# A change to a kernel

A Trainium2 kernel in raw Bass. Each change is traced through the code before it is run; then its result is given, and at the end why.

## The inputs

From the reference program:

~~~python
D_MODEL = 1024
BATCH = 1
SEQ = 512
DEPTH = 1
HEAD_DIM = 64
A_HEADS = 8
A_KV_HEADS = 2
IDX_HEADS = 8
IDX_DIM = 64
TOPK_MAX = 256
B_HEADS = 8
B_KV_HEADS = 2
WINDOW = 128
Q_BLOCK = 128
D_FF = 4 * D_MODEL
ROPE_THETA = 10000.0
RMS_EPS = 1e-6
LN_EPS = 1e-6
A_Q = A_HEADS * HEAD_DIM
A_KV = A_KV_HEADS * HEAD_DIM
IDX_Q = IDX_HEADS * IDX_DIM
B_Q = B_HEADS * HEAD_DIM
B_KV = B_KV_HEADS * HEAD_DIM
SPLIT_SIZES = (A_Q, A_KV, A_KV, IDX_Q, IDX_DIM, IDX_HEADS, B_Q, B_KV, B_KV, D_MODEL, D_MODEL)
D_IN = sum(SPLIT_SIZES)
GLA_HEADS = 4
GLA_DK = 64
GLA_DV = 128
GLA_KEY_W = GLA_HEADS * GLA_DK
GLA_VAL_W = GLA_HEADS * GLA_DV
GLA_GATE_RANK = 16
GLA_GATE_NORMALIZER = 16.0
GLA_CHUNK = 64
POOL_GROUPS = 4
POOL_WINDOWS = (2, 4, 8, 16)
POOL_W = D_MODEL // 2
POOL_GW = POOL_W // POOL_GROUPS
IN_WIDTHS = (GLA_KEY_W, GLA_KEY_W, GLA_VAL_W, GLA_VAL_W, GLA_GATE_RANK, POOL_W, D_MODEL, D_MODEL)
D_IN_2 = sum(IN_WIDTHS)
N_GROUPS = 4
EXPERTS_PER_GROUP = 8
TOP_K_IN_GROUP = 2
def setup_inputs(seed=0):
    out = dict(first_inputs(seed))
    for name, value in second_inputs(seed + 1).items():
        if name != "x":
            out[name + "_2"] = value
    return out
def setup_inputs(seed=0):
    import zlib
    import numpy as np
    out = dict(_drawn_inputs(seed))
    spreads = {}
    factors = {'idx_k_norm_b': 3.016,
     'sinks': 6.735,
     'b_router_group_2': 2.918,
     'b_router_expert_2': 4.677}
    for name, (base, spread) in spreads.items():
        noise = np.random.default_rng([zlib.crc32(name.encode()), seed]).standard_normal(out[name].shape)
        drawn = base * np.exp(spread * noise) if base else spread * noise
        out[name] = __import__('jax').numpy.asarray(drawn.astype(out[name].dtype))
    for name, factor in factors.items():
        out[name] = (out[name] * factor).astype(out[name].dtype)
    return out
~~~

## The kernel

This version passes the check below. Parts that the changes do not touch are left out, as marked.

~~~python
from contextlib import ExitStack
import concourse.bass as bass
from concourse import mybir
F32 = mybir.dt.float32
F32R = mybir.dt.float32r
I32 = mybir.dt.int32
ALU = mybir.AluOpType
ACT = mybir.ActivationFunctionType
AX = mybir.AxisListType.X
P = 128
L = 512
D = 1024
NT, NK = L // P, D // P
HD, HEADS, REP = 64, 8, 4
# ... lines 15 to 17 left out
DV, GH, CHUNK = 128, 4, 64
NCH = L // CHUNK
WINDOWS = (2, 4, 8, 16)
NG, EPG, NE, DE = 4, 8, 32, 256
ROWS = 64
PAIRS = NE // 2
OVER = 16
COLS = PAIRS + OVER
# ... lines 26 to 28 left out
UNITS_E = PAIRS + 1
LAST_E = UNITS_E - 1
def column(q):
    return q if q < EXTRA_AT else PAIRS if q == EXTRA_AT else q - 1
# ... lines 33 to 36 left out
QUARTERS_E = [(g, slice(k, k + 4)) for g in range(2) for k in (0, 4)]
# ... lines 38 to 41 left out
SKIP = 1 << 20
# ... lines 43 to 47 left out
CONST_COLS = {}
_at = 0
for _name, _n in (("ident", P), ("before", P), ("causal", P), ("earlier", P), ("pair_causal", P),
                  ("cos", L), ("sin", L), ("cos_tok", NT * 32), ("sin_tok", NT * 32),
                  ("inv_count", 4 * 16), ("iota", P), ("down4", NG), ("down8", EPG), ("row_id", 2 * NT)):
# ... lines 53 to 55 left out
RING = 4
# ... lines 57 to 93 left out
    before, after = (min(ROUNDS, -(-ROUNDS * s // (PAIRS_A - GROUP))) for s in (step, step + 1))
# ... lines 95 to 152 left out
def gated_blocks(nc, A, out):
    sems, stack = {}, ExitStack()
    def S(name):
        if name not in sems:
            sems[name] = stack.enter_context(nc.semaphore(name))
        return sems[name]
    with stack:
# ... lines 160 to 186 left out
        def const(name, rows=P):
            a, b = CONST_COLS[name]
            return con[0:rows, a:b]
        ident = const("ident")
# ... lines 191 to 195 left out
        wr, brt, route_end = lay(route_at, ("wr", [P, NK, NG + NE]), ("brt", [P, NG + NE]))
# ... lines 197 to 248 left out
        picks, at_row, placed, prod, cmp_, temps_end = lay(
            b_at + words([P, X_BUFS, D]), ("picks", [P, 2, NT * NE]), ("at_row", [P, 2 * NT, ROWS]),
            ("placed", [P, 2 * NT, 3, NE]), ("prod", [P, 2, NT * NE]), ("cmp", [P, NE, 7]))
# ... lines 252 to 257 left out
        tabi, over_n, steps64, over_at, _ = lay(low_at + words([P, 2, NK, P]) + words([P, 2, DE]),
                                       ("tabi", [P, 2, COLS], I32), ("over_n", [1, 32], I32), ("steps64", [P, 8]),
                                       ("over_at", [P, 2], I32))
        slotv = place("slotv", [P, 2, COLS], route_at)
        gfin = place("gfin", [P, D], base + 4 * CONST_COLS["cos"][0])
        lg, gw, vals, pos, pos_q, over_v, _ = lay(
            base + 4 * CONST_COLS["cos_tok"][0], ("lg", [P, NT, NG + NE]), ("gw", [P, 16, NT]),
# ... lines 265 to 268 left out
        hot = place("hot", [P, NT, P], base + 4 * CONST_COLS["before"][0])
        assert max(end1, end2, end3) <= nc.sbuf_usable_end
        bank = [stack.enter_context(nc.psum_tensor(f"bank{i}", [P, L], F32)) for i in range(RING)]
        side = [stack.enter_context(nc.psum_tensor(f"side{i}", [P, L], F32)) for i in range(4)]
# ... lines 273 to 307 left out
        def _(sp):
# ... lines 309 to 311 left out
            def load_chunk(c, wait, *views):
                if wait is not None:
# ... lines 314 to 358 left out
            for q in range(QUARTERS):
                load_group(C_MLP + 2 * NK * q, NK, w_up_v, D * q)
                if q == 0:
# ... lines 362 to 367 left out
                    sp.dma_start(wr[:, :, 0:NG], A["w_router_group_2"][0].rearrange("(k p) g -> p k g", p=P),
                                 allow_slow_non_contiguous=True).then_inc(S("route_in"), 16)
                    sp.dma_start(brt[:, 0:NG], A["b_router_group_2"][0].partition_broadcast(P)).then_inc(S("route_in"), 16)
                    sp.dma_start(brt[:, NG:], A["b_router_expert_2"][0].rearrange("g e -> (g e)").partition_broadcast(P))                      .then_inc(S("route_in"), 16)
                sp.dma_start(wr[:, :, NG + EPG * q:NG + EPG * (q + 1)],
# ... lines 373 to 382 left out
            def load_gate_up(n, e, loaded, halves=(0, 1)):
                at_ = slice(e, e + 1) if isinstance(e, int) else bass.ds(e, 1)
# ... lines 385 to 388 left out
            def load_down(n, e, loaded):
                at_ = slice(e, e + 1) if isinstance(e, int) else bass.ds(e, 1)
                sp.dma_start(dn[n][:, :, :].rearrange("p (o j) n -> p o (j n)", o=1), wd_v[:, at_, :])\
                  .then_inc(loaded, 16)
            def gate_up(n):
                if expert_at(n) is not None:
# ... lines 395 to 399 left out
            def down(n):
                load_down(n % D_BUFS, extra[0] if expert_at(n) is None else expert_at(n), S(f"down_in{n % D_BUFS}"))
# ... lines 402 to 470 left out
            for i in range(NT):
                sp.wait_ge(S("final_out"), i + 1)
                sp.dma_start(out[i * P:(i + 1) * P, :], y2[:, i, 1, :]).then_inc(S("stored"), 16)
            sp.wait_ge(S("stored"), 16 * NT)
        @block.gpsimd
        def _(pool):
            def second_part(slot, wait):
                pool.wait_ge(hi_made, wait)
                for n in range(PIECES):
                    at = slice(n * D // PIECES, (n + 1) * D // PIECES)
                    ins = nc.gpsimd.tensor_tensor(wlo[:, slot, at], raw[:, slot, at], whi[:, slot, at].bitcast(F32),
                                                  ALU.subtract)
                ins.then_inc(lo_made, 1)
            with pool.Fori(0, N_CHUNKS // RING) as i:
                for u in range(RING):
# ... lines 486 to 495 stand in the diff
            def scatter(n, slots, done):
                pool.indirect_dma_start(y2_rows, bass.IndirectOffsetOnAxis(ap=slots, axis=0), ye[:, n, :], None,
                                        bounds_check=slot_bound, oob_is_err=False).then_inc(done, 16)
            for q in range(X_BUFS):
                gather(q, tabi[:, 1, column(q):column(q) + 1], S(f"gathered{q}"))
            pool.wait_ge(S("slots_ready"), 1)
            pool.wait_ge(S("y_zeroed"), 16 * 2 * NT)
            over = None
            for q in range(LAST_E):
                pool.wait_ge(S("y_made"), q + 1)
                scatter(q % 2, tabi[:, 0, column(q):column(q) + 1], S(f"scattered{q % 2}"))
                n = q + X_BUFS
                if n < UNITS_E:
                    if n == EXTRA_AT:
                        pool.wait_ge(S("over_listed"), 1)
                    gather(n % X_BUFS, tabi[:, 1, column(n):column(n) + 1], S(f"gathered{n % X_BUFS}"))
                elif over is None:
                    over = over_count(pool)
            def overflow(i):
                pool.wait_ge(S("over_free"), i)
                nc.gpsimd.tensor_copy(over_at[:, 1:2], tabi[:, 1, bass.ds(i + PAIRS, 1)]).then_inc(S("over_rows_set"), 1)
                pool.wait_ge(S("slots_ready"), 1)
# ... lines 518 to 520 left out
                nc.gpsimd.tensor_copy(over_at[:, 0:1], tabi[:, 0, bass.ds(i + PAIRS, 1)]).then_inc(S("over_slots_set"), 1)
                pool.wait_ge(S("slots_ready"), 1)
# ... lines 523 to 528 left out
        def x_t_of(k):
            return bank[k - 3] if k in X_IN_BANKS else side_of(("x_t", k))
        def side_of(name):
            return side[jobs.at[name] % 4]
        def out_bank(c):
            return bank[c % 2 if C_UNITS <= c < C_BR else c % RING]
        def tail_bank(i, n):
            return (side[0], side[1], side[2], side[3], bank[0], bank[1], bank[2], bank[3])[2 * i + n]
# ... lines 537 to 549 left out
        def _(act):
# ... lines 551 to 559 left out
            def split_first(stage, hi, k, src, gain):
                ins = a(hi[:, k, :], src, ACT.Copy) if gain is None else \
                    a(hi[:, k, :], src, ACT.Copy, scale=gain[:, k:k + 1])
                ins.then_inc(S("first_parts"), 1)
            def squares(n, src, gain=None, of="sq_made", added="sum_added"):
                if n >= 2:
                    act.wait_ge(S(added), n - 1)
                ins = a(sq[:, n % 2, :], src, ACT.Square) if gain is None else \
                    a(sq[:, n % 2, :], src, ACT.Square, scale=gain)
                ins.then_inc(S(of), 1)
            def guess(src, n, dst=None, width=D, tmp=None, preload=True):
                dst = rs[:, :] if dst is None else dst
                tmp = nt0[:, :] if tmp is None else tmp
# ... lines 573 to 575 left out
                chain(a(dst, tmp, ACT.Exp, scale=-0.5), S("guess_made"))
# ... lines 577 to 588 left out
            chain(a(all_gains, bank[0][:, 0:row], ACT.Copy), S("gains_set"))
# ... lines 590 to 657 left out
            for s in range(STEPS):
# ... lines 659 to 669 left out
                if s < PAIRS_A:
                    b, qt, k0, nk, j = unit(s)
                    act.wait_ge(S("logits_made"), s + 1)
                    for half in range(2):
                        t, h = pbuf[:, 2 * (s % 2) + half, 0:nk * P], j + 4 * half
                        a(t, t, ACT.Exp, bias=nm[:, s // GROUP, h:h + 1],
# ... lines 676 to 678 left out
                if s % GROUP == 1 and 5 <= s <= GROUP * NT + 1:
                    g = s // GROUP - 1
                    act.wait_ge(S("sinks_shifted"), g + 1)
                    a(es[:, g, :], es[:, g, :], ACT.Exp).then_inc(S("sinks_exp"), 1)
                if s % GROUP == GROUP - 1 and s >= 2 * GROUP - 1:
# ... lines 684 to 687 left out
                    a(att[:, k:k + 4, qt * P:(qt + 1) * P], bank[2 + g % 2][:, :].rearrange("p (f q) -> p f q", q=P),
# ... lines 689 to 696 left out
            def mix_parts(first, stage, hi, gates=None):
                for m in range(NK):
                    if gates is not None:
# ... lines 700 to 740 left out
            for j in range(2):
                wait_freed(act, ("z", j))
                chain(a(az[:, j, :], zs[:, j, :], ACT.Abs))
                chain(a(az[:, j, :], az[:, j, :], ACT.Exp, scale=-1.0))
# ... lines 745 to 747 left out
            for j in range(2):
                act.wait_ge(S("decay_summed"), j + 1)
                a(az[:, j, :], cs[:, j, :], ACT.Exp, scale=1.0 / 16.0).then_inc(S("decays"), 1)
                a(zs[:, j, :], cs[:, j, :], ACT.Exp, scale=-1.0 / 16.0).then_inc(S("decays"), 1)
            for j in range(2):
                act.wait_ge(S("decay_left"), j + 1)
                a(cs[:, j, :], cs[:, j, :], ACT.Exp, scale=1.0 / 16.0).then_inc(S("decays"), 1)
# ... lines 755 to 806 left out
                act.wait_ge(S("x_turned"), m + 1)
                if m >= 2:
                    act.wait_ge(S(f"x_stored{m % 2}"), 16 * (m // 2))
                a(x_out[:, m % 2, :, :].rearrange("p i f -> p (i f)"), side[1 + m % 2][:, :], ACT.Copy, scale=0.5)\
                    .then_inc(S("x_rows_made"), 1)
                act.wait_ge(S("x_rows_made"), m + 1)
                act.dma_start(x_rows.rearrange("(i p) f -> p i f", p=P)[:, :, m * P:(m + 1) * P], x_out[:, m % 2, :, :])\
                    .then_inc(S(f"x_stored{m % 2}"), 16)
            for m in range(NK):
                first_part(C_OUT2 + m + AHEAD)
                if m:
                    rows_out(m - 1)
                act.wait_ge(chunk_freed, C_OUT2 + m + 1)
                squares(m, xT[:, m, :], None, "sq4_made", "sum4_added")
            nc.scalar.preload_act_table_set("natural_log_exp_and_others")
            act.wait_ge(S("sums_full"), 1)
# ... lines 823 to 829 stand in the diff
            act.wait_ge(S("values_listed"), 1)
            over = None
            def silu_and_turned(q):
                j, p = q % 2, column(q)
                if q < LAST_E:
                    act.wait_ge(S("gate_up_done"), q + 1)
                else:
                    act.wait_ge(S("last_gates_done"), 1)
                a(hid[:, j, :].rearrange("s (j q) -> s q j", j=2), bank[j][:, 0:DE].rearrange("s (q j) -> s q j", j=2),
                  ACT.Silu, scale=slotv[:, 0, p:p + 1]).then_inc(S("silu_made"), 1)
                act.wait_ge(S("hid_turned"), q + 1)
                a(hidT[:, j, :], side[2][:, 0:DE], ACT.Copy).then_inc(S("hid_t_made"), 1)
            for q in range(LAST_E):
                if q == EXTRA_AT:
                    act.wait_ge(S("over_listed"), 1)
                silu_and_turned(q)
                if q == EXTRA_AT:
                    over = over_count(act)
            def overflow(i):
                act.wait_ge(S("over_gate_up_done"), i)
                nc.scalar.copy(over_v[:, 0:1], slotv[:, 0, bass.ds(i + PAIRS, 1)]).then_inc(S("over_scale_set"), 1)
                act.wait_ge(S("over_scale_set"), i)
                a(hid[:, 1, :].rearrange("s (j q) -> s q j", j=2), bank[1][:, 0:DE].rearrange("s (q j) -> s q j", j=2),
# ... lines 853 to 858 left out
            for n in range(NT):
                act.wait_ge(S("final_sum"), n + 1)
                chain(a(xe[:, n % X_BUFS, :], y2[:, n, 0, :], ACT.Square, accum_out=gw[:, 12, n:n + 1]))
                guess(gw[:, 12, n:n + 1], 10 + n, gw[:, 13, n:n + 1], D, gw[:, 14, n:n + 1], False)
        @block.vector
        def _(dve):
# ... lines 865 to 867 left out
            def refine(src, dst=None, width=D, tmp=None, tmp2=None, freed=None, made=None):
                dst = rs[:, :] if dst is None else dst
                tmp = nt0[:, :] if tmp is None else tmp
                tmp2 = ssum[:, :] if tmp2 is None else tmp2
# ... lines 872 to 877 left out
            def second(stage, hi, lo, k, src, gain, before=0):
                dve.wait_ge(S("first_parts"), STAGE_AT[stage] + before + k + 1)
                first = hi[:, k, :].bitcast(F32)
                if gain is None:
# ... lines 882 to 885 left out
            def add_squares(n, m, total=None, made="sq_made", added="sum_added"):
                total = ssum if total is None else total
# ... lines 888 to 913 left out
            chain(v.tensor_tensor(const("cos"), const("cos"), rs[:, :], ALU.mult))
            chain(v.tensor_tensor(const("sin"), const("sin"), rs[:, :], ALU.mult))
            def take(c, dst, by=None):
                dve.wait_ge(chunk_done, c + 1)
                chain(v.tensor_tensor(dst, out_bank(c)[0:dst.shape[0], :], (rs[:, :] if by is None else by)[0:dst.shape[0], :],
                                      ALU.mult), chunk_freed)
            def rope(c, to):
                r = ROPED.index(c)
                dve.wait_ge(S("rot_made"), r + 1)
                chain(v.tensor_tensor(rt1[:, :], out_bank(c)[:, :], const("cos"), ALU.mult), chunk_freed)
                chain(v.tensor_tensor(rot[:, r % 2, :], rot[:, r % 2, :], const("sin"), ALU.mult))
# ... lines 925 to 942 left out
            for n, op in ((0, ALU.mult), (1, ALU.add)):
                chain(v.tensor_tensor(ikn[:, :, :], ikn[:, :, :],
                                      lnwb[:, n, :].unsqueeze(1).broadcast_to([P, NT, HD]), op))
            cos_t, sin_t = (const(n).rearrange("p (t f) -> p t f", f=32) for n in ("cos_tok", "sin_tok"))
# ... lines 947 to 969 left out
            for n in range(SCORES):
# ... lines 971 to 980 left out
                if h == HEADS - 1:
                    own = score[:, qt - 1, qt * P:w]
                    chain(v.tensor_tensor(own, own, const("causal"), ALU.add))
# ... lines 984 to 998 left out
            for s in range(STEPS):
# ... lines 1000 to 1002 left out
                if s < PAIRS_A:
                    b, qt, k0, nk, j = unit(s)
                    g = s // GROUP
                    if qt == 0:
                        bias = const("causal")
# ... lines 1008 to 1030 left out
                if s % GROUP == 2 and s >= GROUP + 2:
# ... lines 1032 to 1036 left out
                    chain(v.reciprocal(mx[:, g, :], den[:, g, :]))
# ... lines 1038 to 1040 left out
                    chain(v.tensor_tensor(o_n[:, g % 2, :].rearrange("p (h d) -> p h d", d=HD),
                                          bank[2 + g % 2][:, :].rearrange("p (h d) -> p h d", d=HD),
                                          mx[:, g, :].unsqueeze(2).broadcast_to([P, HEADS, HD]), ALU.mult),
# ... lines 1044 to 1073 left out
            for q in range(QUARTERS):
# ... lines 1075 to 1083 left out
                if q == 1:
                    dve.wait_ge(S("small2_in"), 16 * 6)
                    chain(v.tensor_tensor(wlow[:, :, :], wlow[:, :, :], g_fin1.unsqueeze(2).broadcast_to([P, NK, 32]), ALU.mult),
# ... lines 1087 to 1128 left out
            for j in range(2):
# ... lines 1130 to 1135 left out
                chain(v.tensor_tensor(by_chunk(cs[:, j, :]), top8[:, 0, :].unsqueeze(2).broadcast_to([P, NCH, CHUNK]),
# ... lines 1137 to 1145 left out
            inv = const("inv_count")
# ... lines 1147 to 1187 left out
            for h in range(GH):
                wait_job(dve, ("scores", h))
                chain(v.tensor_tensor(scT[:, h, :].rearrange("p (j t) -> p j t", t=P),
                                      side_of(("scores", h))[:, :].rearrange("p (j t) -> p j t", t=P),
                                      const("pair_causal").unsqueeze(1).broadcast_to([P, NT, P]), ALU.mult), freed)
# ... lines 1193 to 1220 left out
            dve.wait_ge(S("route_in"), 16 * (NG + 3))
            chain(v.tensor_tensor(wr[:, :, :], wr[:, :, :], g_n2.unsqueeze(2).broadcast_to([P, NK, NG + NE]), ALU.mult),
# ... lines 1223 to 1225 left out
            chain(v.tensor_copy(earlier_r[:, :], const("earlier")))
            chain(v.tensor_scalar(picks_r[:, NT, :], const("iota")[:, 0:NE], 0.0, None, ALU.mult))
            chain(v.tensor_scalar(steps64[:, :], const("iota")[:, 0:8], float(ROWS), float(ROWS), ALU.mult, ALU.add))
            chain(v.memset(tabi[:, :, :], SKIP))
# ... lines 1230 to 1234 left out
            norm = gw[:, 13, :]
            refine(bank[3][:, 0:NT], norm, D, gw[:, 14, :], gw[:, 15, :])
            chain(v.tensor_tensor(lg[:, :, :], side[0][:, 0:NT * (NG + NE)].rearrange("p (t e) -> p t e", t=NT),
                                  norm.unsqueeze(2).broadcast_to([P, NT, NG + NE]), ALU.mult))
            chain(v.tensor_tensor(lg[:, :, :], lg[:, :, :], brt[:, :].unsqueeze(1).broadcast_to([P, NT, NG + NE]), ALU.add))
            def spread(t, w):
                return t.unsqueeze(2).broadcast_to([P, NT, w])
            def first_largest(x, w, peak, down, to):
                chain(v.tensor_reduce(gw[:, peak, :], x, AX, ALU.max))
                chain(v.tensor_tensor(to, x, spread(gw[:, peak, :], w), ALU.is_equal))
                chain(v.tensor_tensor(to, to, down.unsqueeze(1).broadcast_to([P, NT, w]), ALU.mult))
                chain(v.tensor_reduce(gw[:, 15, :], to, AX, ALU.max))
                chain(v.tensor_tensor(to, to, spread(gw[:, 15, :], w), ALU.is_equal))
            flat = cmp_[:, :, :].rearrange("p e n -> p (e n)")
            def tile3(n, w):
                return flat[:, n:n + NT * w].rearrange("p (t w) -> p t w", w=w)
            group, logit, one, rest, two = (tile3(n, w) for n, w in ((0, NG), (16, EPG), (48, EPG), (80, EPG), (112, EPG)))
            first_largest(lg[:, :, 0:NG], NG, 0, const("down4"), group)
            own = prod[:, 0, :].rearrange("p (t e g) -> p t e g", t=NT, g=NG)
            chain(v.tensor_tensor(own, lg[:, :, NG:].rearrange("p t (g e) -> p t e g", e=EPG),
                                  group.unsqueeze(2).broadcast_to([P, NT, EPG, NG]), ALU.mult))
            chain(v.tensor_reduce(logit, own, AX, ALU.add))
            first_largest(logit, EPG, 4, const("down8"), one)
            chain(v.scalar_tensor_tensor(rest, one, -1.0e38, logit, ALU.mult, ALU.add))
            first_largest(rest, EPG, 5, const("down8"), two)
            by_expert = [picks[:, k, :].rearrange("p (t g e) -> p t g e", t=NT, g=NG) for k in range(2)]
            for to, pick in zip(by_expert, (one, two)):
                chain(v.tensor_tensor(to, group.unsqueeze(3).broadcast_to([P, NT, NG, EPG]),
# ... lines 1263 to 1281 stand in the diff
            chain(v.tensor_reduce(pos[:, :], prod[:, :, :].rearrange("p k (t e) -> p (k t) e", e=NE), AX, ALU.add))
            rows64 = const("iota")[:, 0:ROWS]
            for k in range(2):
# ... lines 1285 to 1290 stand in the diff
                chain(v.tensor_scalar(by_k[:, k, :, 1], norm, 2.0, None, ALU.mult))
            chain(v.tensor_tensor(by_k[:, 0, :, 2], gw[:, 2, :], gw[:, 8, :], ALU.mult))
# ... lines 1293 to 1315 stand in the diff
            def rows_turned(j, used):
                for n in range(2):
                    dve.wait_ge(S("xe_used"), 2 * used - 1 + n)
                    js = slice(4 * n, 4 * n + 4)
                    v.tensor_tensor(xeT[:, j, js, :], side[n][:, :].rearrange("p (j s) -> p j s", s=P),
                                    g_rows[:, js].unsqueeze(2).broadcast_to([P, 4, P]), ALU.mult).then_inc(S("xe_t_made"), 1)
            def hidden(j, scale, made, up=None):
                dve.wait_ge(S("silu_made"), made)
                h = hid[:, j, :].rearrange("s (j q) -> s q j", j=2)
                up = bank[j][:, DE:] if up is None else up
                v.scalar_tensor_tensor(h, up.rearrange("s (q j) -> s q j", j=2), scale, h, ALU.mult, ALU.mult)\
                    .then_inc(S("hid_made"), 1)
            def y_out(j, n_x, gate, down_done, scattered, scatters):
                dve.wait_ge(S("down_done"), down_done)
                if scattered is not None:
                    dve.wait_ge(scattered, scatters)
                for n in range(2):
                    cols = slice(n * L, (n + 1) * L)
                    ins = v.scalar_tensor_tensor(ye[:, j, cols], bank[2 + n][:, :], gate, xe[:, n_x, cols], ALU.mult, ALU.add)
                ins.then_inc(S("y_made"), 1)
            def place_overflow():
                cnt = prod[:, 0, 0:NE]
                extra, upto, before = (prod[:, 0, NE * n:NE * (n + 1)] for n in range(1, 4))
                chain(v.tensor_scalar(cnt, side[3][:, NT * NE:NT * NE + NE], -1.0, None, ALU.add))
                chain(v.tensor_tensor(cmp_[:, :, :], cnt.unsqueeze(2).broadcast_to([P, NE, 7]),
                                      steps64[:, 0:7].unsqueeze(1).broadcast_to([P, NE, 7]), ALU.is_ge))
                chain(v.tensor_reduce(extra, cmp_[:, :, :], AX, ALU.add))
# ... lines 1343 to 1345 left out
                chain(v.tensor_tensor(below, upto[0:1, :].unsqueeze(1).broadcast_to([1, OVER, NE]),
                                      const("iota", 1)[:, 0:OVER].unsqueeze(2).broadcast_to([1, OVER, NE]), ALU.is_le))
                chain(v.tensor_reduce(prod[0:1, 1, 0:OVER], below, AX, ALU.add))
                chain(v.tensor_scalar(prod[0:1, 1, 0:OVER], prod[0:1, 1, 0:OVER], float(NE - 1), None, ALU.min))
                chain(v.tensor_copy(over_n[0:1, 1:1 + OVER], prod[0:1, 1, 0:OVER]))
                chain(v.tensor_copy(over_n[0:1, 0:1], upto[0:1, NE - 1:NE]), S("over_ready"))
                far = cmp_[:, 0:2 * NT, :]
                chain(v.tensor_tensor(far, pos[:, :].unsqueeze(2).broadcast_to([P, 2 * NT, 7]),
                                      steps64[:, 0:7].unsqueeze(1).broadcast_to([P, 2 * NT, 7]), ALU.is_ge))
                chain(v.tensor_reduce(pos_q[:, :], far, AX, ALU.add))
                chain(v.scalar_tensor_tensor(pos[:, :], pos_q[:, :], -float(ROWS), pos[:, :], ALU.mult, ALU.add))
                chain(v.tensor_tensor(at_row[:, :, :], rows64.unsqueeze(1).broadcast_to([P, 2 * NT, ROWS]),
                                      every(pos[:, :], ROWS), ALU.is_equal))
                mine = placed[:, :, 0, :]
                chain(v.tensor_tensor(mine, picks8, before.unsqueeze(1).broadcast_to([P, 2 * NT, NE]), ALU.mult))
                chain(v.tensor_reduce(pos[:, :], mine, AX, ALU.add))
                chain(v.tensor_tensor(pos[:, :], pos[:, :], pos_q[:, :], ALU.add))
                chain(v.tensor_scalar(pos_q[:, :], pos_q[:, :], 0.0, -1000.0, ALU.is_equal, ALU.mult))
                chain(v.scalar_tensor_tensor(pos[:, :], pos[:, :], -1.0, pos_q[:, :], ALU.add, ALU.add))
                in_col = flat[:, 0:2 * NT * OVER].rearrange("p (a o) -> p a o", o=OVER)
                chain(v.tensor_tensor(in_col, const("iota")[:, 0:OVER].unsqueeze(1).broadcast_to([P, 2 * NT, OVER]),
                                      every(pos[:, :], OVER), ALU.is_equal))
                chain(v.tensor_tensor(placed[:, :, :, 0:OVER], in_col.unsqueeze(2).broadcast_to([P, 2 * NT, 3, OVER]),
                                      vals[:, :, :].unsqueeze(3).broadcast_to([P, 2 * NT, 3, OVER]), ALU.mult), S("over_placed"))
            def list_overflow():
                dve.wait_ge(S("over_table_full"), 1)
                table = side[3][LOW_ROWS, 192:192 + 3 * OVER]
                list_rows(table[:, 0:OVER], LOW_ROWS, EXTRA, OVER, None, None)
                chain(v.tensor_copy(slotv[LOW_ROWS, :, EXTRA], table[:, OVER:].rearrange("p (n c) -> p n c", n=2)), S("over_listed"))
# ... lines 1375 to 1388 left out
            def overflow(i):
                v.tensor_copy(over_v[:, 1:3], slotv[:, :, bass.ds(i + PAIRS, 1)].rearrange("p n c -> p (n c)"))\
# ... lines 1391 to 1393 left out
                for n in range(2):
                    js = slice(4 * n, 4 * n + 4)
                    v.tensor_tensor(xeT[:, 1, js, :], side[n][:, :].rearrange("p (j s) -> p j s", s=P),
                                    g_rows[:, js].unsqueeze(2).broadcast_to([P, 4, P]), ALU.mult)\
# ... lines 1398 to 1400 left out
                v.scalar_tensor_tensor(h, bank[1][:, DE:].rearrange("s (q j) -> s q j", j=2), over_v[:, 1:2], h,
# ... lines 1402 to 1404 left out
                for n in range(2):
                    cols = slice(n * L, (n + 1) * L)
                    ins = v.scalar_tensor_tensor(ye[:, 1, cols], bank[2 + n][:, :], over_v[:, 2:3],
                                                 xe[:, (LAST_E - 1) % X_BUFS, cols], ALU.mult, ALU.add)
# ... lines 1409 to 1414 left out
            hidden(LAST_E % 2, slotv[:, 0, column(LAST_E):column(LAST_E) + 1], UNITS_E, bank[1 - LAST_E % 2][:, DE:])
            y_of(LAST_E)
            dve.wait_ge(S("gain_in"), 16)
            for i in range(NT + 1):
# ... lines 1419 to 1425 left out
                if i >= 1:
                    one_ = slice(i - 1, i)
                    refine(gw[:, 12, one_], gw[:, 13, one_], D, gw[:, 14, one_], gw[:, 15, one_])
                    chain(v.scalar_tensor_tensor(y2[:, i - 1, 1, :], y2[:, i - 1, 0, :], gw[:, 13, one_], gfin[:, :],
                                                 ALU.mult, ALU.mult), S("final_out"))
        @block.tensor
        def _(pe):
# ... lines 1433 to 1440 left out
            def chunk(slot, done, hi, lo, ready, counts, two, free, between=None, order=range(NK)):
                pe.wait_ge(lo_made, done)
                if free is not None:
                    pe.wait_ge(chunk_freed, free)
                for k in order:
                    if between is not None:
                        between(k)
                    pe.wait_ge(ready, counts[k])
                    b = side[slot] if two and k >= 4 else bank[slot]
                    w_hi, w_lo = (w[:, slot, k * P:(k + 1) * P] for w in (whi, wlo))
# ... lines 1451 to 1464 left out
            def dense(i):
                c, k = C_MIXED + i // NK, i % NK
                slot, b = c % RING, out_bank(c)
# ... lines 1468 to 1470 left out
                w_hi, w_lo = (w[:, slot, k * P:(k + 1) * P] for w in (whi, wlo))
# ... lines 1472 to 1482 left out
            def keep_busy(b, n):
                for _ in range(n):
                    mm(b[:, 0:P], ones[:, :], ones[:, :], start=True, stop=True)
            pe.wait_ge(S("ones_set"), 1)
            keep_busy(side[0], 16)
            for i in range(NT):
                pe.wait_ge(S(f"x_in{i}"), 16)
            def turn_x_in(k):
                b = bank[k - 3] if k in X_IN_BANKS else open_job(("x_t", k))
# ... lines 1492 to 1500 left out
            turn(bank[0][:, 0:50], gains[:, :]).then_inc(S("gains_turned"), 1)
# ... lines 1502 to 1509 left out
            for i in range(NT):
                ins = mm(b[:, i * P:(i + 1) * P], x_rs[:, i:i + 1].broadcast_to([P, P]), ident, start=True, stop=True)
# ... lines 1512 to 1525 left out
            for n in range(SCORES):
# ... lines 1527 to 1533 left out
                rows = slice(HD * (h % 2), HD * (h % 2 + 1))
                b = open_job(("index", n))
                close_job(mm(b[:, 0:(qt + 1) * P], iqT[rows, h // 2, qt * P:(qt + 1) * P],
                             ikT[rows, 0:(qt + 1) * P], start=True, stop=True))
# ... lines 1538 to 1543 left out
            for s in range(STEPS):
                if s < PAIRS_A:
                    br, qt, k0, nk, j = unit(s)
                    pe.wait_ge(S("roped"), ROPED.index((8 if br == "b" else 13) + j) + 1)
                    for half in range(2):
                        rows = slice(HD * half, HD * (half + 1))
                        b = open_job(("logits", s, half))
                        close_job(mm(b[:, 0:nk * P], qT[br][rows, j, qt * P:(qt + 1) * P],
                                     kT[br][rows, k0 * P:(k0 + nk) * P], start=True, stop=True))
                for i in dense_part(s, 0):
                    dense(i)
                if 2 <= s < PAIRS_A + 2:
# ... lines 1556 to 1564 left out
                    for half in range(2):
                        h = j + 4 * half
                        wait_freed(pe, ("probs_t", p, half))
                        for t in range(nk):
                            ins = mm(bank[2 + g % 2][:, h * HD:(h + 1) * HD], pT[:, half, t * P:(t + 1) * P],
# ... lines 1570 to 1573 left out
                if s % GROUP == GROUP - 1 and s >= 2 * GROUP - 1:
                    g = s // GROUP - 1
                    pe.wait_ge(S("outs_made"), g + 1)
                    for f in range(4):
                        ins = turn(bank[2 + g % 2][:, f * P:(f + 1) * P], o_n[:, g % 2, f * P:(f + 1) * P])
# ... lines 1579 to 1634 left out
            def increments(*pair):
                banks = [open_job(("inc", n)) for n in pair]
                for j in range(2):
                    for e in range(2):
                        h = 2 * j + e
                        for b, n in zip(banks, pair):
                            rows = slice(CHUNK * (n % 2), CHUNK * (n % 2 + 1))
                            ins = mm(b[HD * e:HD * (e + 1), j * DV:(j + 1) * DV],
                                     kend_tok[rows, n // 2, j * P + HD * e:j * P + HD * (e + 1)],
                                     gv_tok[rows, n // 2, h * DV:(h + 1) * DV], start=True, stop=True)
                            if (j, e) == (1, 1):
                                close_job(ins)
            def scores_of(j):
                banks = [open_job(("scores", 2 * j + e)) for e in range(2)]
                for t in range(NT):
                    cols = slice(t * P, (t + 1) * P)
                    for e, b in enumerate(banks):
                        rows = slice(HD * e, HD * (e + 1))
                        ins = mm(b[:, cols], kdec[rows, j, cols], qdec[rows, j, cols], start=True, stop=True)
                        if t == NT - 1:
                            close_job(ins)
            def heads_of(j):
                banks = [open_job(("o", 2 * j + e)) for e in range(2)]
                for t in range(NT):
                    cols = slice(t * P, (t + 1) * P)
                    for e, b in enumerate(banks):
                        h = 2 * j + e
                        mm(b[:, cols], gv_tok[:, t, h * DV:(h + 1) * DV], scT[:, h, cols], start=True, stop=False)
                    for n in range(2 * t, 2 * t + 2):
                        if n:
                            at_ = slice(n * CHUNK, (n + 1) * CHUNK)
                            for e, b in enumerate(banks):
                                rows = slice(HD * e, HD * (e + 1))
                                ins = mm(b[:, at_], gst[rows, j, n, :], qdec[rows, j, at_], start=False, stop=n % 2 == 1)
# ... lines 1669 to 1704 left out
            def route(m):
                pe.wait_ge(chunk_freed, C_OUT2 + m + 1)
                for i in range(NT):
                    mm(side[0][:, i * (NG + NE):(i + 1) * (NG + NE)], xT[:, m, i * P:(i + 1) * P], wr[:, m, :],
                       start=(m, i) == (0, 0), stop=m == NK - 1, skip_group_check=True)
            def beside(m):
                def between(k):
                    if k == 3 and m:
                        turn_x(m - 1)
                        route(m - 1)
                    if k == 6 and m == NK - 1:
                        pe.wait_ge(chunk_freed, C_OUT2)
                        pe.wait_ge(S("sum4_added"), NK - 1)
                        for i in range(NT):
                            mm(bank[3][:, i:i + 1], ssum[:, i * P:(i + 1) * P], ones[:, 0:1], start=i == 0, stop=False,
                               skip_group_check=True)
                return between
            pe.wait_ge(S("route_w"), 1)
            for m in range(NK):
                c = C_OUT2 + m
                chunk(c % RING, c + 1, *inR, False, c - RING + 1, beside(m))
            route(NK - 1)
            pe.wait_ge(S("sq4_made"), NK)
            for i in range(NT):
                ins = mm(bank[3][:, i:i + 1], sq[:, (NK - 1) % 2, i * P:(i + 1) * P], ones[:, 0:1], start=False,
# ... lines 1730 to 1736 stand in the diff
            for j in range(NT):
                ins = mm(side[3][:, (j + 1) * NE:(NT + 1) * NE].rearrange("p (t e) -> p t e", e=NE), ones_r[:, :],
                         picks_r[:, j:j + 1, :].broadcast_to([P, NT - j, NE]), start=False, stop=j == NT - 1,
                         skip_group_check=True)
            ins.then_inc(S("places_full"), 1)
            def table_of(b, what):
                for kt in range(2 * NT):
                    if what == "ids" and kt % NT == 0:
                        pe.wait_ge(S("picks_placed"), kt // NT + 1)
                    for odd in range(2):
                        rhs = placed[:, kt, :, :].rearrange("p n (c two) -> p two n c", two=2)[:, odd, :, :]
                        rhs = rhs[:, 0, :] if what == "ids" else rhs[:, 1:3, :]
                        n = PAIRS if what == "ids" else 2 * PAIRS
                        to = b[ROWS * odd:ROWS * (odd + 1), 0:n]
                        ins = mm(to if what == "ids" else to.rearrange("p (n c) -> p n c", n=2), at_row[:, kt, :], rhs,
                                 start=kt == 0, stop=kt == 2 * NT - 1)
                return ins
            table_of(bank[1], "ids").then_inc(S("table_full"), 1)
            pe.wait_ge(S("values_placed"), 1)
            table_of(bank[2], "values").then_inc(S("values_full"), 1)
            def turn_rows(n_x, gathered, count, made):
                pe.wait_ge(gathered, count)
                if made is not None:
# ... lines 1760 to 1764 left out
            def gate_up(j, weights, rows_made):
                for k in range(NK):
                    if k % 4 == 0:
                        pe.wait_ge(S("xe_t_made"), rows_made - 1 + k // 4)
                    for h, w in enumerate(weights):
                        ins = mm(bank[j][ROWS * h:ROWS * (h + 1), :].rearrange("s (g n) -> s g n", g=2),
                                 xeT[:, j, k, ROWS * h:ROWS * (h + 1)], w[:, :, k, :], start=k == 0, stop=k == NK - 1)
# ... lines 1772 to 1777 left out
            def down(j, weights, hid_t_made, y_made):
                pe.wait_ge(S("hid_t_made"), hid_t_made)
                if y_made is not None:
                    pe.wait_ge(S("y_made"), y_made)
                for k in range(2):
                    for n in range(2):
                        for h, w in enumerate(weights):
                            ins = mm(bank[2 + n][ROWS * h:ROWS * (h + 1), :],
                                     hidT[:, j, k * P + ROWS * h:k * P + ROWS * (h + 1)],
# ... lines 1787 to 1793 left out
                down(q % 2, [dn[n % D_BUFS] for n in places_of(q)], q + 1, q if q else None)
            def first_gate_up():
                for n in places_of(0):
                    pe.wait_ge(S(f"gu_in{n}"), 32)
                for i, (g, ks) in enumerate(QUARTERS_E):
                    pe.wait_ge(S("xe_t_made"), 1 + ks.start // 4)
                    for k in range(ks.start, ks.stop):
                        for h, n in enumerate(places_of(0)):
                            ins = mm(bank[0][ROWS * h:ROWS * (h + 1), g * DE:(g + 1) * DE],
                                     xeT[:, 0, k, ROWS * h:ROWS * (h + 1)], gu[n][:, g, k, :], start=k == 0, stop=k == NK - 1)
                    ins.then_inc(S("first_used" if i < len(QUARTERS_E) - 1 else "gate_up_done"), 1)
            def gate_up_of(q):
                if q == 0:
                    first_gate_up()
                    return
                for n in places_of(q):
# ... lines 1810 to 1816 stand in the diff
                turn_rows_of(q + 1)
                if q == 0:
                    pe.wait_ge(S("over_placed"), 1)
                    for kt in range(2 * NT):
                        ins = mm(side[3][0:ROWS, 192:192 + 3 * OVER].rearrange("p (n o) -> p n o", o=OVER),
                                 at_row[:, kt, :], placed[:, kt, :, 0:OVER], start=kt == 0, stop=kt == 2 * NT - 1)
                    ins.then_inc(S("over_table_full"), 1)
                turn_hidden(q % 2, q + 1)
                down_of(q)
                if q == EXTRA_AT:
                    over = over_count(pe)
            def overflow(i):
                pe.wait_ge(S("xe_t_made"), 2 * UNITS_E)
                pe.wait_ge(S("over_gathered"), i * 16)
                over_x = xe[:, (LAST_E - 1) % X_BUFS, :].rearrange("s (p j) -> s j p", j=NK)
                for k in range(NK):
# ... lines 1833 to 1836 left out
                for k in range(NK):
                    ins = mm(bank[1][0:ROWS, :].rearrange("s (g n) -> s g n", g=2), xeT[:, 1, k, 0:ROWS],
# ... lines 1839 to 1845 left out
                for k in range(2):
                    for n in range(2):
                        ins = mm(bank[2 + n][0:ROWS, :], hidT[:, 1, k * P:k * P + ROWS],
# ... lines 1849 to 1852 left out
            for g, loaded, done in ((0, "last_gates", "last_gates_done"), (1, "last_ups", "gate_up_done")):
                pe.wait_ge(S(loaded), 32)
                j = LAST_E % 2
                b = bank[j][:, 0:DE] if g == 0 else bank[1 - j][:, DE:]
                for k in range(NK):
                    for h, n in enumerate(places_of(LAST_E)):
                        ins = mm(b[ROWS * h:ROWS * (h + 1), :], xeT[:, j, k, ROWS * h:ROWS * (h + 1)],
# ... lines 1860 to 1863 left out
            pe.wait_ge(S("hot_made"), 1)
            pe.wait_ge(S("y_made"), UNITS_E)
            for i in range(NT):
                for n in range(2):
                    mm(tail_bank(i, n)[:, :], hot[:, i, :], ye[:, LAST_E % 2, n * L:(n + 1) * L], start=True, stop=True)\
                        .then_inc(S("last_rows"), 1)
def kernel(**inputs):
# ... lines 1871 to 1880 left out
    rows = lambda a: _np.broadcast_to(a, (P, a.shape[-1]))
    parts = {
# ... lines 1883 to 1887 left out
        "inv_count": rows(count[None]), "iota": rows(_np.arange(P)[None]),
        "down4": rows(_np.arange(NG, 0, -1)[None]), "down8": rows(_np.arange(EPG, 0, -1)[None]),
# ... lines 1890 to 1902 left out
~~~

## The check

Each version is built for the chip and then run in the instruction-level simulator with its race detector on. The run must end, and the outputs must be finite and agree with the reference within bounds. A version can fail by a data race, a semaphore race, a deadlock, NaN or inf, wrong values, a read of memory that it has not written, or a refusal by the build. The simulator fills memory that was never written with NaN and refuses most reads of bytes that still belong to an earlier tile.

## Change 1, to the kernel above

~~~diff
--- before.py
+++ after.py
@@ -486,10 +486,10 @@
                     second_part(u, RING * i + (u + 1))
             for c in range(N_CHUNKS // RING * RING, N_CHUNKS):
                 second_part(c % RING, c + 1)
+            row_bound, slot_bound = pool.to_reg(L - 1), pool.to_reg(2 * L - 1)
             for n in range(2):
                 pool.wait_ge(S(f"x_stored{n}"), 16 * NK // 2)
             pool.wait_ge(S("rows_ready"), 1)
-            row_bound, slot_bound = pool.to_reg(L - 1), pool.to_reg(2 * L - 1)
             def gather(n, rows, done):
                 pool.indirect_dma_start(xe[:, n, :], None, x_rows, bass.IndirectOffsetOnAxis(ap=rows, axis=0),
                                         bounds_check=row_bound, oob_is_err=False).then_inc(done, 16)
@@ -823,7 +823,8 @@
             guess(bank[3][:, 0:NT], 9, gw[:, 13, :], D, gw[:, 14, :], False)
             rows_out(NK - 1)
             act.wait_ge(S("group_shifted"), 1)
-            a(prod[:, 1, 0:NT * NG], prod[:, 1, 0:NT * NG], ACT.Exp).then_inc(S("group_exp"), 1)
+            above = cmp_[:, :, :].rearrange("p e n -> p (e n)")[:, 144:144 + NT * NG]
+            a(above, above, ACT.Exp).then_inc(S("group_exp"), 1)
             act.wait_ge(S("expert_shifted"), 1)
             a(gw[:, 6, :], gw[:, 6, :], ACT.Exp).then_inc(S("expert_exp"), 1)
             nc.scalar.preload_act_table_set("silu_and_others")
@@ -1263,19 +1264,13 @@
                                       pick.unsqueeze(2).broadcast_to([P, NT, NG, EPG]), ALU.mult))
             chain(v.tensor_tensor(picks_r[:, 0:NT, :].rearrange("p t e -> p (t e)"), picks[:, 0, :], picks[:, 1, :], ALU.add),
                   S("picks_made"))
-            shifted = prod[:, 1, 0:NT * NG].rearrange("p (t g) -> p t g", g=NG)
+            shifted = flat[:, 144:144 + NT * NG].rearrange("p (t g) -> p t g", g=NG)
             chain(v.tensor_tensor(shifted, lg[:, :, 0:NG], spread(gw[:, 0, :], NG), ALU.subtract), S("group_shifted"))
             chain(v.tensor_tensor(gw[:, 6, :], gw[:, 5, :], gw[:, 4, :], ALU.subtract), S("expert_shifted"))
             picks8 = picks[:, :, :].rearrange("p k (t e) -> p (k t) e", e=NE)
             ids8 = const("row_id")
             every = lambda x, w: x.unsqueeze(2).broadcast_to([P, 2 * NT, w])
             chain(v.tensor_tensor(placed[:, :, 0, :], picks8, every(ids8, NE), ALU.mult))
-            dve.wait_ge(S("group_exp"), 1)
-            chain(v.tensor_reduce(gw[:, 1, :], shifted, AX, ALU.add))
-            chain(v.reciprocal(gw[:, 2, :], gw[:, 1, :]))
-            dve.wait_ge(S("expert_exp"), 1)
-            chain(v.tensor_scalar(gw[:, 7, :], gw[:, 6, :], 1.0, None, ALU.add))
-            chain(v.reciprocal(gw[:, 8, :], gw[:, 7, :]))
             dve.wait_ge(S("places_full"), 1)
             place_of = side[3][:, 0:NT * NE]
             chain(v.tensor_tensor(prod[:, :, :], place_of.unsqueeze(1).broadcast_to([P, 2, NT * NE]), picks[:, :, :], ALU.mult))
@@ -1285,6 +1280,23 @@
                 eight = slice(NT * k, NT * (k + 1))
                 chain(v.tensor_tensor(at_row[:, eight, :], rows64.unsqueeze(1).broadcast_to([P, NT, ROWS]),
                                       pos[:, eight].unsqueeze(2).broadcast_to([P, NT, ROWS]), ALU.is_equal), S("picks_placed"))
+            dve.wait_ge(S("group_exp"), 1)
+            chain(v.tensor_reduce(gw[:, 1, :], shifted, AX, ALU.add))
+            chain(v.reciprocal(gw[:, 2, :], gw[:, 1, :]))
+            dve.wait_ge(S("expert_exp"), 1)
+            chain(v.tensor_scalar(gw[:, 7, :], gw[:, 6, :], 1.0, None, ALU.add))
+            chain(v.reciprocal(gw[:, 8, :], gw[:, 7, :]))
+            def list_rows(table, rows, cols, n, rows_made, slots_made):
+                skip, back, slot = (prod[rows, 0, w * n:(w + 1) * n] for w in range(3))
+                chain(v.tensor_scalar(skip, table, 0.0, float(SKIP), ALU.is_equal, ALU.mult))
+                chain(v.tensor_scalar(back, table, float(L + 1), -float(L), ALU.is_ge, ALU.mult))
+                chain(v.scalar_tensor_tensor(slot, table, -1.0, skip, ALU.add, ALU.add))
+                chain(v.tensor_tensor(tabi[rows, 1, cols], slot, back, ALU.add), rows_made)
+                chain(v.tensor_copy(tabi[rows, 0, cols], slot), slots_made)
+                return slot, back
+            ALL_ROWS, LOW_ROWS, FIRST, EXTRA = slice(0, P), slice(0, ROWS), slice(0, PAIRS), slice(PAIRS, COLS)
+            dve.wait_ge(S("table_full"), 1)
+            slot, back = list_rows(bank[1][:, 0:PAIRS], ALL_ROWS, FIRST, PAIRS, S("rows_ready"), S("slots_ready"))
             by_k = vals[:, :, :].rearrange("p (k t) n -> p k t n", k=2)
             for k in range(2):
                 chain(v.tensor_copy(by_k[:, k, :, 0], ids8[:, NT * k:NT * (k + 1)]))
@@ -1293,23 +1305,12 @@
             chain(v.tensor_tensor(by_k[:, 1, :, 2], by_k[:, 0, :, 2], gw[:, 6, :], ALU.mult))
             chain(v.tensor_tensor(placed[:, :, 1:3, :], picks8.unsqueeze(2).broadcast_to([P, 2 * NT, 2, NE]),
                                   vals[:, :, 1:3].unsqueeze(3).broadcast_to([P, 2 * NT, 2, NE]), ALU.mult), S("values_placed"))
-            def list_rows(table, rows, cols, n, rows_made, slots_made):
-                skip, back, slot = (prod[rows, 0, w * n:(w + 1) * n] for w in range(3))
-                chain(v.tensor_scalar(skip, table, 0.0, float(SKIP), ALU.is_equal, ALU.mult))
-                chain(v.tensor_scalar(back, table, float(L + 1), -float(L), ALU.is_ge, ALU.mult))
-                chain(v.scalar_tensor_tensor(slot, table, -1.0, skip, ALU.add, ALU.add))
-                chain(v.tensor_tensor(tabi[rows, 1, cols], slot, back, ALU.add), rows_made)
-                chain(v.tensor_copy(tabi[rows, 0, cols], slot), slots_made)
-                if slots_made is not None:
-                    token = gw[:, 8, 0:1]
-                    chain(v.tensor_tensor(token, slot[:, PAIRS - 1:PAIRS], back[:, PAIRS - 1:PAIRS], ALU.add))
-                    for i in range(NT):
-                        chain(v.tensor_scalar(gw[:, 9, i:i + 1], token, -float(i * P), None, ALU.add))
-                    chain(v.tensor_tensor(hot[:, :, :], const("iota").unsqueeze(1).broadcast_to([P, NT, P]),
-                                          gw[:, 9, :].unsqueeze(2).broadcast_to([P, NT, P]), ALU.is_equal), S("hot_made"))
-            ALL_ROWS, LOW_ROWS, FIRST, EXTRA = slice(0, P), slice(0, ROWS), slice(0, PAIRS), slice(PAIRS, COLS)
-            dve.wait_ge(S("table_full"), 1)
-            list_rows(bank[1][:, 0:PAIRS], ALL_ROWS, FIRST, PAIRS, S("rows_ready"), S("slots_ready"))
+            token = gw[:, 8, 0:1]
+            chain(v.tensor_tensor(token, slot[:, PAIRS - 1:PAIRS], back[:, PAIRS - 1:PAIRS], ALU.add))
+            for i in range(NT):
+                chain(v.tensor_scalar(gw[:, 9, i:i + 1], token, -float(i * P), None, ALU.add))
+            chain(v.tensor_tensor(hot[:, :, :], const("iota").unsqueeze(1).broadcast_to([P, NT, P]),
+                                  gw[:, 9, :].unsqueeze(2).broadcast_to([P, NT, P]), ALU.is_equal), S("hot_made"))
             chain(v.memset(slotv[:, :, :], 0.0))
             dve.wait_ge(S("values_full"), 1)
             chain(v.tensor_copy(slotv[:, :, FIRST], bank[2][:, 0:2 * PAIRS].rearrange("p (n c) -> p n c", n=2)), S("values_listed"))
@@ -1730,7 +1731,7 @@
                          stop=i == NT - 1, skip_group_check=True)
             ins.then_inc(S("sums_full"), 1)
             turn_x(NK - 1)
-            keep_busy(bank[0], 28)
+            keep_busy(bank[0], 25)
             pe.wait_ge(S("picks_made"), 1)
             mm(side[3][:, 0:(NT + 1) * NE], earlier_r[:, :], picks_r[:, :, :].rearrange("p t e -> p (t e)"),
                start=True, stop=False, skip_group_check=True)
@@ -1810,7 +1811,7 @@
                     pe.wait_ge(S(f"gu_in{n % GU_BUFS}"), gu_landings(n))
                 gate_up(q % 2, [gu[n % GU_BUFS] for n in places_of(q)], 2 * q + 2)
             over = None
-            keep_busy(bank[0], 20)
+            keep_busy(bank[0], 16)
             turn_rows_of(0)
             for q in range(LAST_E):
                 gate_up_of(q)
~~~

### Trace

1. Hunks in order.
 - Pool: `row_bound, slot_bound = pool.to_reg(...)` moves above the waits on `x_stored0`, `x_stored1` and `rows_ready`.
 - ACT: the group Exp works in place on `cmp_` words 144:160 instead of `prod[:, 1, 0:16]`.
 - DVE: `shifted` moves to `flat[:, 144:160]`, and the `group_exp`/`expert_exp` waits with their reductions move below the `at_row` writes.
 - DVE: `list_rows` and the `table_full` wait move above the `vals` and `values_placed` work. `list_rows` now returns `slot, back`.
 - DVE: the `token`/`hot` code leaves `list_rows` and follows `values_placed`.
 - PE: `keep_busy(bank[0], 28)` becomes 25, and `keep_busy(bank[0], 20)` becomes 16.

2. Pool registers. Both values are constants, L - 1 = 511 and 2L - 1 = 1023. The move stands after the `Fori` and the remainder loop of `second_part`. `gather` and `scatter` are defined below it and use the same names. The waits still stand before the first `gather(q, ...)`, so no DMA is freed early.

3. New home of `shifted`. `cmp_` is [P, 32, 7], or 224 words per partition. The views are `group` 0:16, `logit` 16:48, `one` 48:80, `rest` 80:112 and `two` 112:144. With NT * NG = 16, `shifted` takes 144:160, which is inside 224 and touches none of them. ACT's `above` is the same range, built from the same rearrange. DVE writes all 16 words by `tensor_tensor(shifted, lg, ..., ALU.subtract)` with `S("group_shifted")`, and ACT waits for that before reading. Both are SBUF operands with whole-partition rows, which ScalarE and VectorE may access.

4. Can DVE overwrite the exponent's bytes while ACT uses them? The next instructions write `gw[:, 6]`, `placed[:, :, 0, :]`, `prod`, `pos` and `at_row`. The full write `tensor_tensor(prod[:, :, :], ...)` now precedes the `group_exp` wait. Under the old address that would have overwritten `prod[:, 1, 0:16]`; the new address is outside `prod`. The next printed writes of `cmp_` are in `place_overflow`. It reads `vals` and `hid`-phase inputs, and its definition comes after the main-line `dve.wait_ge(S("group_exp"), 1)`, so any call of it follows that wait. This closes.

5. `gw` rows. ACT replaces `gw[:, 6]` by its Exp after `expert_shifted`. Between that increment and the `expert_exp` wait, DVE writes no `gw` row. Then `gw[:, 1]`, 2, 7 and 8 are made, all before `by_k[:, 0, :, 2] = gw[:, 2] * gw[:, 8]` and the following multiply by `gw[:, 6]`. `token` is `gw[:, 8, 0:1]` and would destroy the first tile's reciprocal if written too early. It is written after `values_placed`, so the multiply that reads `gw[:, 8]` has finished through the chain.

6. What did the removed early `group_exp` wait also protect? It proved that ACT had passed `rows_out(NK - 1)`. Now `at_row` and `picks_placed` can precede this. `rows_out(7)` reads `side[2]` and writes `x_out[:, 1]`, then starts a DMA from it.
 - PSUM: after `picks_placed`, PE writes `bank[1]`. ACT's remaining PSUM reads are `bank[3]` and `side[2]`, which are other banks.
 - `bank[1]` earlier held an output chunk. `route(NK - 1)` waits `chunk_freed` at C_OUT2 + 8, so that reader is done.
 - SBUF: could `x_out` lie under `at_row`? Its address is left out. The old `group_exp` wait covered ACT's issue of the store but not the DMA's completion, which Pool waits for through `x_stored`. The old wait therefore would not have made such an overlap safe, and no printed line shows an overlap.
 - `sq` and `xT` readers on ACT: PE waits `sq4_made` at NK before `sums_full`, and DVE passed `places_full`, which PE issues later.
 No fault follows from the printed lines.

7. The gathers. `rows_ready` now comes before `values_placed`. Pool can fill `xe` while DVE computes `vals` and `placed[:, :, 1:3]`. The layout starts `picks` at `b_at + words([P, X_BUFS, D])`, leaving that span before the temporaries. DVE still waits `group_exp` and `expert_exp` before `table_full`, so the older ACT work is finished when `rows_ready` fires, as before.

8. Handshake between PE and DVE. DVE raises `picks_placed` to 1 at k = 0 and to 2 at k = 1. PE waits 1 at kt = 0 and 2 at kt = 4, reads `at_row` and `placed[:, kt, 0, :]`, and raises `table_full`. It needs no values for this. DVE meanwhile waits `group_exp` and `expert_exp`; of DVE's signals ACT needs only `group_shifted` and `expert_shifted` for these two, already raised. DVE then waits `table_full`, lists rows, and raises `values_placed`. PE waits for it, fills `bank[2]`, and raises `values_full`. DVE waits that last. The old order had `values_placed` before `table_full`; is there a cycle in the new one? PE's `table_full` stands above its `values_placed` wait, so there is none.

9. Does placing values clash with the ids matmuls? `rhs` for ids takes index 0 of the dimension of 3, while DVE writes `placed[:, :, 1:3, :]`. The bytes are disjoint, and DVE now writes after `table_full` anyway. DVE's reads of `bank[1]` end before `values_placed`; PE cannot enter `bank[2]` before this. The Trainium skill's PSUM page asks for separation by bank and quadrant; these accesses are in sequence.

10. Lifetime of `slot` and `back`. With n = 16, `skip` is `prod[:, 0, 0:16]`, `back` is 16:32 and `slot` is 32:48. The `pos` reduction, which read `prod`, is complete by the chain. Between `list_rows` and `token` the writes go to `vals` and `placed`, neither of them `prod`. Column PAIRS - 1 = 15 is thus intact. `place_overflow`, which rewrites `prod`, is defined and used later.

11. Second use of `list_rows`. `list_overflow` passes `None, None`, for which the removed branch never ran. Its table calculation is unchanged and its ignored return is harmless. `ALL_ROWS`, `LOW_ROWS`, `FIRST` and `EXTRA` are defined before the first use. `hot_made` still rises once; PE waits for it only in the tail.

12. `hot` overlays `before` onward, 512 words: `before`, `causal`, `earlier`, `pair_causal`. It is written even later than before, and reads `iota`, outside that span. `slotv` is zeroed after it and filled after `values_full`; ACT uses it after `values_listed`, as before.

13. Filler matmuls. Both calls write `bank[0][:, 0:P]` with `start=True, stop=True`; 25 and 16 instead of 28 and 20 carry no increment. PE queue order is unchanged, and `first_gate_up` starts its own groups in `bank[0]` with `start=k == 0`. No count depends on them.

14. Weighing: the riskiest access is ACT's in-place Exp beside DVE's earlier overwrite of `prod`; the range `flat[:, 144:144 + NT * NG]` closes it, with `group_exp` before the reduction. The earlier `table_full` wait has no cycle, and `slot`, `back` and `gw[:, 8]` survive to their last reads. What remains is hidden aliasing of `at_row`, for which nothing printed gives evidence. The forecast is a pass.

Verdict before the run: it passes the check (chance of passing: 91 in 100).

### Result

The version passed the check. It also gave the right result on a Trainium2 chip.

## Why change 1 passed

A near version failed with a data race:

~~~text
RaceCondition: Single-core race (core 0)
WRITE(prod_158) without proper synchronization with prior op WRITE(prod_158) which is Activation instruction #649, but this WRITE is only synchronized with Activation instructions through #646.
Prior Instruction I-2766 : ACT Activation wait:S[group_shifted]>=1 out=[dt.float32@prod_158_set+128:[[256, 128], [1, 16]]] in=[dt.float32@prod_158_set+128:[[256, 128], [1, 16]], 0, 1, 0] func=ActivationFunctionType.Exp  update:S[group_exp]++1
[cut]
~~~

From that version to this one:

~~~diff
--- before.py
+++ after.py
@@ -824,5 +824,6 @@
             rows_out(NK - 1)
             act.wait_ge(S("group_shifted"), 1)
-            a(prod[:, 1, 0:NT * NG], prod[:, 1, 0:NT * NG], ACT.Exp).then_inc(S("group_exp"), 1)
+            above = cmp_[:, :, :].rearrange("p e n -> p (e n)")[:, 144:144 + NT * NG]
+            a(above, above, ACT.Exp).then_inc(S("group_exp"), 1)
             act.wait_ge(S("expert_shifted"), 1)
             a(gw[:, 6, :], gw[:, 6, :], ACT.Exp).then_inc(S("expert_exp"), 1)
@@ -1264,5 +1265,5 @@
             chain(v.tensor_tensor(picks_r[:, 0:NT, :].rearrange("p t e -> p (t e)"), picks[:, 0, :], picks[:, 1, :], ALU.add),
                   S("picks_made"))
-            shifted = prod[:, 1, 0:NT * NG].rearrange("p (t g) -> p t g", g=NG)
+            shifted = flat[:, 144:144 + NT * NG].rearrange("p (t g) -> p t g", g=NG)
             chain(v.tensor_tensor(shifted, lg[:, :, 0:NG], spread(gw[:, 0, :], NG), ALU.subtract), S("group_shifted"))
             chain(v.tensor_tensor(gw[:, 6, :], gw[:, 5, :], gw[:, 4, :], ALU.subtract), S("expert_shifted"))
~~~

The change moves `dve.wait_ge(S("group_exp"), 1)` below `chain(v.tensor_tensor(prod[:, :, :], place_of...` and below the `at_row` writes. DVE therefore rewrites all of `prod` with nothing that says ACT's group Exp has finished. What keeps this right is the new home of `shifted` and `above`: `flat[:, 144:144 + NT * NG]`, words 144:160 of the 224 in `cmp_`, past `two` at 112:144 and outside `prod`. The reduction of `shifted` still follows the `group_exp` wait, and the only later printed writes of `cmp_`, in `place_overflow`, come after that wait.

The near version differs only in these two address lines. Its message names the ACT Exp I-2766, in place on `prod` at offset 128 of 256, 16 words, which is `prod[:, 1, 0:16]`. The later WRITE to `prod` is synchronised with Activation only through #646, while the Exp is #649. That write is likely the full-width `prod` multiply; the message shown does not print the second instruction. In the kernel before the change the same address was safe because the `group_exp` wait stood above the multiply. The rule, from the message, is that a write must be synchronised with the earlier write of the same bytes on another engine.

The trace in hindsight. The forecast was right. Step 4 decided it: it named the full `prod` write as the one that would overwrite the old address, and the new range as the cure.

Step 4 says `place_overflow` "reads `vals` and `hid`-phase inputs"; its printed lines read `side[3]`, `steps64`, `pos`, `picks8`, `iota` and `vals` beside its own scratch, and nothing of `hid`. Step 5 says that before the `expert_exp` wait "DVE writes no `gw` row"; it writes `gw[:, 1, :]` and `gw[:, 2, :]` there, which are disjoint from row 6. Step 12 says `hot` "is written even later than before"; the same DVE instructions precede it in both versions.

Step 6 left `x_out` against `at_row` open because the address is left out; the pass shows no race there in the simulator.

To carry over. When a wait on another engine's in-place result moves down a queue, check every read and write it now follows against the bytes that engine is still working on; scratch shared with those accesses needs a separate range or, above them, a wait that covers that result.
